# A change to a kernel

A Trainium2 kernel in raw Bass. Each change is traced through the code before it is run; then its result is given, and at the end why.

## The inputs

From the reference program:

~~~python
D_MODEL = 1024
BATCH = 1
SEQ = 512
DEPTH = 2
CHUNK = 64
CONV_W = 4
BR_W = 512
N_BRANCH = 3
DN_HEADS = 4
DN_DK = 128
DN_DV = 128
LRU_W = BR_W
LRU_BLOCKS = 8
LRU_BLK = LRU_W // LRU_BLOCKS
LRU_C = 8.0
LA_HEADS = 8
LA_HD = 64
LA_PAST = 8
LA_BAND = (LA_PAST + 1) * CHUNK
REL_CLIP = 128
MEM_LEN = 256
XA_HEADS = 4
XA_HD = D_MODEL // XA_HEADS
D_FF = 2816
ALPHA = (2 * DEPTH) ** 0.25
BETA = (8 * DEPTH) ** -0.25
LN_EPS = 1e-5
NORM_EPS = 1e-6
NEG_INF = -1e30
SPLITS = (DN_HEADS * DN_DK, DN_HEADS * DN_DK, DN_HEADS * DN_DV, DN_HEADS * DN_DV,
          DN_HEADS, DN_HEADS, LRU_W, LRU_W, LA_HEADS * LA_HD, LA_HEADS * LA_HD,
          LA_HEADS * LA_HD, N_BRANCH * D_MODEL)
N_IN = sum(SPLITS)
kernel_name = "hybrid_deltanet_rglru_chunkattn_deepnorm"
~~~

The reference program's inputs, by name, type and shape:

~~~text
x: float32 [1, 512, 1024]
mem: float32 [1, 256, 1024]
ln_g: float32 [2, 4, 1024]
ln_b: float32 [2, 4, 1024]
ffn_w12: float32 [2, 2, 1024, 5632]
ffn_w3: float32 [2, 2, 2816, 1024]
mix_w_in: float32 [2, 1024, 7688]
dn_conv_w: float32 [2, 4, 1536]
dn_a_log: float32 [2, 4]
dn_dt_bias: float32 [2, 4]
dn_norm_w: float32 [2, 128]
lru_conv_w: float32 [2, 4, 512]
lru_conv_b: float32 [2, 512]
lru_gate_w: float32 [2, 2, 8, 64, 64]
lru_gate_b: float32 [2, 2, 512]
lru_lambda: float32 [2, 512]
la_rel_bias: float32 [2, 8, 257]
w_branch: float32 [2, 3, 512, 1024]
mix_w_out: float32 [2, 1024, 1024]
xa_wq: float32 [2, 1024, 1024]
xa_wkv: float32 [2, 1024, 2048]
xa_wo: float32 [2, 1024, 1024]
~~~

## The kernel

This version passes the check below. Parts that the changes do not touch are left out, as marked.

~~~python
from contextlib import ExitStack, contextmanager
import numpy as np
import concourse.bass as bass
from concourse import mybir
F32 = mybir.dt.float32
F32R = mybir.dt.float32r
ALU = mybir.AluOpType
ACT = mybir.ActivationFunctionType
AX = mybir.AxisListType
P = 128
DEPTH = 2
SEQ = 512
DM = 1024
KD = DM // P
FF = 2816
KF = FF // P
BRW = 512
KB = BRW // P
NBR = 3
HA = 8
HDA = 64
# ... lines 22 to 26 left out
REL = 128
ALPHA = (2 * DEPTH) ** 0.25
LN_EPS = 1e-5
# ... lines 30 to 36 stand in the diff
PHASES = [("ffn_up0", 2 * KF, 2 * KF), ("ffn_down0", KD, 3 * KD), ("att_qk", 2 * KB, 2 * KB),
          ("att_v", CH, CH), ("lru_x", KB, KB), ("lru_g", KB, KB), ("mixer", 16 * HN, 13 * HN), ("mix_out", KD, KD), ("mem_k", KD, KD), ("mem_v", 4, KD),
          ("x_q", KD, KD), ("x_out", KD, KD), ("ffn_up1", 2 * KF, 2 * KF), ("ffn_down1", KD, 3 * KD)]
# ... lines 40 to 45 left out
def mixer_tiles():
    tiles, unit = [], 0
    def add(kind, a, b, at=0, ends=True):
# ... lines 49 to 61 left out
    for d in range(0, KD, 2):
        add("gate", 0, d)
        add("gate", 0, d + 1)
        add("up", 0, d, 0, ends=False)
        add("up", 0, d + 1, KB)
    return tiles
MIXER = mixer_tiles()
# ... lines 69 to 82 stand in the diff
FREE_D, FREE_A = {}, {}
_d = _a = 0
for _name, _tiles, _units in PHASES:
# ... lines 86 to 89 left out
P_LNG, P_LNB = 0, 4 * KD
# ... lines 91 to 99 left out
C_ID, C_CAUSAL, C_FLIP, C_LEVEL = 0, P, 2 * P, 3 * P
# ... lines 101 to 103 left out
        self.sem, self.per_layer, self.start = handle, per_layer, start
    def at(self, layer, n):
        return layer * self.per_layer + (self.start + n)
class StepSignal:
    def __init__(self, handle, steps, rounds):
        self.sem, self.steps, self.rounds, self.next = handle, steps, rounds, 0
    def after(self, layer, rnd, step):
        n = len(self.steps)
        return layer * (n * self.rounds) + rnd * n + (self.steps.index(step) + 1)
    def done(self, ins, step):
        assert self.steps[self.next % len(self.steps)] == step, (step, self.steps[self.next % len(self.steps)])
        self.next += 1
        return ins.then_inc(self.sem, 1)
class Chain:
    def __init__(self, eng, handle):
        self.eng, self.sem, self.base, self.n = eng, handle, 0, 0
    def link(self, ins):
        self.n += 1
        ins.then_inc(self.sem, 1)
        self.eng.wait_ge(self.sem, self.base + self.n)
    @contextmanager
    def loop(self, count, links):
        with self.eng.Fori(0, count) as i:
            base, n = self.base, self.n
            self.base = base + i * links
# ... lines 129 to 146 stand in the diff
           + [f"h{p}" for p in range(KB)] + [f"{x}{p}" for p in range(KB) for x in ("g_arg", "y", "y_lo")])
def trunk(nc, xT, memT, stream, par_d, ba_w_d, gate_w_d, table_d, const_d, ext_d, outT):
    with ExitStack() as ctx:
        def sem(name):
            return ctx.enter_context(nc.semaphore(name))
        def sb(name, shape, dt=F32, scope=ctx):
            return scope.enter_context(nc.sbuf_tensor(name, shape, dt))
# ... lines 154 to 157 left out
        wh = sb("wh", [P, SLOTS, UNIT], F32R)
        wl = sb("wl", [P, SLOTS, UNIT], F32R)
        const = sb("const", [P, CONST])
        par = sb("par", [P, PAR])
        tmp = [sb(f"tmp{n}", [P, SEQ]) for n in range(4)]
        y_sum = sb("y_sum", [P, SEQ])
# ... lines 164 to 170 stand in the diff
        warm = sb("warm", [P, 1])
        with ExitStack() as ffn:
            hh = sb("hh", [P, KF, SEQ], F32R, ffn)
            hl = sb("hl", [P, KF, SEQ], F32R, ffn)
        with ExitStack() as mix:
# ... lines 176 to 181 left out
            with ExitStack() as att:
# ... lines 183 to 185 left out
                bias = sb("bias", [P, HA, 2 * P], F32, att)
# ... lines 187 to 199 left out
            with ExitStack() as dn:
                yah = sb("yah", [P, KB, SEQ], F32R, dn)
                yal = sb("yal", [P, KB, SEQ], F32R, dn)
                with ExitStack() as heads:
                    dt_ = sb("decay", [P, CH, P], F32, heads)
                    mt = sb("mt", [P, CH, P], F32, heads)
                    qk = sb("qk", [P, CH, P], F32, heads)
                    kg = sb("kg", [P, CH, P], F32, heads)
                    kd = sb("kd", [P, CH, P], F32, heads)
                    vk = sb("vk", [P, CH, P], F32, heads)
                    dx = sb("dx", [P, 3, SEQ], F32, heads)
                    dz = sb("dz", [P, 2, SEQ], F32, heads)
                    dc = sb("dc", [P, 3, SEQ], F32, heads)
# ... lines 213 to 233 left out
        os_, tt = eg, dt_
        ident = const[:, C_ID:C_ID + P]
# ... lines 236 to 243 left out
        unit_loaded = [sem(f"unit_loaded{s}") for s in range(SLOTS)]
        hi_step, unit_split, unit_begun = sem("hi_step"), sem("unit_split"), sem("unit_begun")
        consts_set, waited_apart = sem("consts_set"), sem("waited_apart")
# ... lines 247 to 267 left out
        lru_act, lru_dve = StepSignal(sem("lru_act"), LRU_ACT, 1), StepSignal(sem("lru_dve"), LRU_DVE, 1)
# ... lines 269 to 273 left out
        dn_pe, dn_act, dn_dve = (StepSignal(sem(n), steps, HN) for n, steps in (("dn_pe", DN_PE), ("dn_act", DN_ACT), ("dn_dve", DN_DVE)))
# ... lines 275 to 281 left out
        dve_step, act_step = sem("dve_step"), sem("act_step")
        acc = ctx.enter_context(nc.psum_tensor("acc", [P, 4, SEQ], F32))
        aux = ctx.enter_context(nc.psum_tensor("aux", [P, 4, SEQ], F32))
        B4, B5, B6, B7 = (aux[:, n, :] for n in range(4))
        def x_sc(n):
            return tmp[(n % 4) // 2][:, (n % 2) * MEM:(n % 2 + 1) * MEM]
        def tiles(bank):
            bank = bank[:, :]
# ... lines 290 to 296 left out
        def _(sp):
# ... lines 298 to 300 left out
            with sp.Fori(1, ROUNDS) as i:
                for s in range(SLOTS):
                    sp.wait_ge(unit_split, i * SLOTS + (s - SLOTS + 1))
                    sp.dma_start(raw[:, s, :], stream[i * SLOTS + s]).then_inc(unit_loaded[s], 16)
# ... lines 305 to 307 left out
        @block.gpsimd
        def _(pool):
# ... lines 310 to 322 stand in the diff
                pool.tensor_tensor(wl[:, s, :], raw[:, s, :], wh[:, s, :].bitcast(F32), ALU.subtract).then_inc(unit_split, 1)
            for s in range(SLOTS):
                pool.wait_ge(unit_loaded[s], 16)
                split(0, s)
            with pool.Fori(1, ROUNDS) as i:
                for s in range(SLOTS):
                    pool.wait_ge(unit_loaded[s], i * 16 + 16)
                    wait_apart(pool, unit_begun, i * SLOTS + (s - SLOTS + 2))
                    split(i, s)
        @block.tensor
        def _(pe):
            def mm(out, w, x, start=True, stop=True):
                return pe.matmul(out, w, x, start=start, stop=stop, skip_group_check=True)
# ... lines 336 to 343 left out
            def unit(out, s, k_tiles, at, rhs, start, stop, ready=None, begins=True):
                for n, k in enumerate(k_tiles):
                    if ready is not None:
                        ready(k)
                    c = slice((at + n) * P, (at + n + 1) * P)
                    last = three(out, wh[:, s, c], wl[:, s, c], *rhs(k), start and n == 0,
                                 stop and n == len(k_tiles) - 1, begins=begins and n == 0)
                return last
            def of_x(k):
# ... lines 353 to 358 left out
            def simple_tile(l, name, n, ready=None, cols=slice(0, SEQ), rhs=of_x, i=0):
                free_bank(l, name, i * 4 + (n - 3))
                unit_here(l, i * 4 + (UNIT0[name] + n))
                unit(acc[:, n % 4, cols], n % SLOTS, range(KD), 0, rhs, True, True, ready).then_inc(acc_ready.sem, 1)
            def first_four(l, name, norm):
                free_bank(l, name, 0)
                ready = x_ready(l, norm)
                for k in range(KD):
                    ready(k)
                    for n in range(4):
# ... lines 369 to 371 left out
                        last = three(acc[:, n, :], wh[:, n, c], wl[:, n, c], *of_x(k), k == 0, k == KD - 1,
                                     begins=k == (KD - 1 if n else 0))
                        if k == KD - 1:
                            last.then_inc(acc_ready.sem, 1)
            def out_projection(l, name, norm, tile):
# ... lines 377 to 383 left out
                mm(B5, mean_w[:, :], sq_sum[:, :]).then_inc(sums_ready.sem, 1)
# ... lines 385 to 389 left out
            def ffn(l, which, norm):
                up, down = f"ffn_up{which}", f"ffn_down{which}"
# ... lines 392 to 397 left out
                def tile(i, n):
                    parts = [range(0, 8), range(8, 16), range(16, KF)]
# ... lines 400 to 405 left out
            def attention(l):
# ... lines 407 to 433 left out
                for m in range(4):
                    mm(aux[:, m, :], flip, bias[:, 2 * m:2 * m + 2, :]).then_inc(bias_flipped.sem, 1)
# ... lines 436 to 451 left out
                def values(h):
                    bank = acc[HDA * (h % 2):HDA * (h % 2) + HDA, (h // 2) % 2, :]
                    pe.wait_ge(turned_out.sem, turned_out.at(l, CH * (h + 1)))
                    if h % 2 == 0 and h >= 4:
                        pe.wait_ge(yc_lo.sem, yc_lo.at(l, h // 2 - 1))
                    for j in range(CH):
                        last = mm(bank[:, j * P:SEQ], av[:, j, h * HDA:(h + 1) * HDA], pt[:, j, j * P:SEQ],
                                  j == 0, j == CH - 1)
                    last.then_inc(att_out.sem, 1)
                score(0)
                score(1)
                for n in range(HA * CH):
# ... lines 464 to 466 left out
                    if n % CH == CH - 1:
                        values(n // CH)
                pe.wait_ge(yc_lo.sem, yc_lo.at(l, KB))
            def rg_lru(l):
                for n in range(KB):
                    simple_tile(l, "lru_x", n)
# ... lines 473 to 479 stand in the diff
                    if p >= 2:
                        pe.wait_ge(lru_act.sem, lru_act.after(l, 0, f"i{p - 2}"))
                    for g in range(2):
                        mm(aux[:, 2 * (p % 2) + g, :], gate_w[:, g, p, :], lc[:, p, :]).then_inc(lru_gates.sem, 1)
                fill(l, FILL_LRU)
                pe.wait_ge(lru_act.sem, lru_act.after(l, 0, "i3"))
            def ba_product(l):
                pe.wait_ge(mix_par_loaded[1], l * 16 + 16)
# ... lines 488 to 505 stand in the diff
                            pe.wait_ge(freed_d.sem, freed_d.at(l, FREE_D["mixer"] + MIXER_D[t - 4]))
                        else:
                            pe.wait_ge(freed_a.sem, freed_a.at(l, FREE_A["mixer"] + MIXER_A[t - 4]))
# ... lines 509 to 522 stand in the diff
                    def dve(step):
                        pe.wait_ge(dn_dve.sem, dn_dve.after(l, h, step))
# ... lines 525 to 546 stand in the diff
                    for m, bank in enumerate((B7, B5)):
                        if m == 1:
                            act("exp_g")
                            dve("decay_min")
                        for n in range(2):
                            c = 2 * m + n
                            tok = slice(c * P, (c + 1) * P)
                            for part in (1, 0):
# ... lines 555 to 557 left out
                    fill(l, FILL["inv0_turned"])
                    dve("t0")
                    act("kg")
                    dve("kd")
                    for c in range(CH):
# ... lines 563 to 568 stand in the diff
                            dve(f"n{s - 1}")
# ... lines 570 to 576 stand in the diff
                            dve("qk")
                        for c in range(CH):
                            last = mm(tiles(B6)[:, c, :], tiles(tmp[2])[:, c, :], tt[:, c, :])
                        done(last, f"qt{s}")
                        if s < LEVELS - 1:
# ... lines 582 to 587 stand in the diff
                    done(last, "w")
                    act("w")
                    dve("q_dec")
                    for c in range(CH):
                        fill(l, FILL.get(f"v{c}", 0))
# ... lines 593 to 601 left out
                        if c:
                            mm(o, state[:, :], dc[:, 0, c * P:(c + 1) * P], True, False)
                        done(mm(o, vn[:, :], qk[:, c, :], c == 0, True), f"o{c}")
                        if c < CH - 1:
# ... lines 606 to 617 stand in the diff
            def of_y(k):
                if k < KB:
                    return yah[:, k, :], yal[:, k, :]
# ... lines 621 to 641 left out
            def cross_attention(l):
# ... lines 643 to 660 left out
                def values(h):
                    pe.wait_ge(x_turned_out.sem, x_turned_out.at(l, CH * (h + 1)))
                    for m in range(2):
                        if h:
                            pe.wait_ge(xo_lo.sem, xo_lo.at(l, 2 * h + m - 1))
                        for j in range(KM):
                            f = slice((2 * h + m) * P, (2 * h + m + 1) * P)
                            last = mm(acc[:, 2 + m, :], xv[:, j, f], tmp[2 + j][:, :], j == 0, j == KM - 1)
                        last.then_inc(x_att_out.sem, 1)
                score(0)
                score(1)
                for n in range(HX * CH):
                    turn(n)
                    if n + 2 < HX * CH:
                        score(n + 2)
                    if n % CH == CH - 1:
# ... lines 677 to 683 stand in the diff
                attention(l)
                rg_lru(l)
                delta(l)
                merge(l)
                wait_apart(pe, freed_a.sem, freed_a.at(l, FREE_A["mixer"] + MIXER_A[-1]))
# ... lines 689 to 701 left out
        def _(act):
            chain = Chain(act, act_step)
            def fn(out, in_, func, **kw):
                return act.activation(out, in_, func, **kw)
            def tile_ready(l, name, n):
                act.wait_ge(acc_ready.sem, acc_ready.at(l, TILE0[name] + 1) + n)
            def ffn_inner(l, which):
                up = f"ffn_up{which}"
                with act.Fori(0, KF // 2) as i:
                    for m in range(2):
                        tile_ready(l, up, i * 4 + 2 * m)
                        act.wait_ge(freed_d.sem, freed_d.at(l, FREE_D[up] + 2 * m) + i * 4)
                        fn(tmp[0][:, :], acc[:, 2 * m, :], ACT.Tanh, scale=0.5).then_inc(silu_th.sem, 1)
                        act.wait_ge(freed_d.sem, freed_d.at(l, FREE_D[up] + 2 * m + 2) + i * 4)
# ... lines 716 to 723 left out
            def layer_norm(l, norm):
                act.wait_ge(variance.sem, variance.at(l, norm + 1))
                fn(tmp[0][:, :], tmp[3][:, :], ACT.Sqrt, bias=eps_0[:, :]).then_inc(deviation.sem, 1)
                act.wait_ge(par_loaded, l * 16 + 16)
                for d in range(KD):
                    act.wait_ge(centred.sem, centred.at(l, norm * KD + d + 1))
                    c = norm * KD + d
                    fn(xf[:, d, :], xf[:, d, :], ACT.Identity, scale=par[:, P_LNG + c:P_LNG + c + 1],
                       bias=par[:, P_LNB + c:P_LNB + c + 1]).then_inc(affine.sem, 1)
                    act.wait_ge(affine.sem, affine.at(l, norm * KD + d + 1))
                    fn(xh[:, d, :], xf[:, d, :], ACT.Copy).then_inc(x_hi.sem, 1)
            def attention(l):
                for n in range(2 * KB):
                    tile_ready(l, "att_qk", n)
                    dst, scale = (aq[:, n, :], HDA ** -0.5) if n < KB else (ak[:, n - KB, :], 1.0)
                    fn(dst, acc[:, n % 4, :], ACT.Copy, scale=scale).then_inc(freed_a.sem, 1)
# ... lines 740 to 755 left out
                for n in range(HA * CH):
# ... lines 757 to 759 left out
                    fn(s, s, ACT.Exp, bias=neg_max[:, n:n + 1], accum_out=row_sum[:, n:n + 1]).then_inc(exps.sem, 1)
# ... lines 761 to 766 left out
            def rg_lru(l):
                def dve(step):
                    act.wait_ge(lru_dve.sem, lru_dve.after(l, 0, step))
                def own(step):
                    act.wait_ge(lru_act.sem, lru_act.after(l, 0, step))
# ... lines 772 to 781 left out
                fn(lam[:, 2, :], lam[:, 1, :], ACT.Exp, scale=-1.0).then_inc(lam_exp.sem, 1)
                act.wait_ge(lam_ready.sem, lam_ready.at(l, 1))
                for p in range(KB):
                    mixer_tile(l, p)
                    for g, dst in enumerate((lr, li)):
                        act.wait_ge(lru_gates.sem, lru_gates.at(l, 2 * p + g + 1))
                        done(fn(dst[:, p, :], aux[:, 2 * (p % 2) + g, :], ACT.Tanh, scale=0.5,
                                bias=lam[:, 6 + g, p:p + 1]), f"{'ri'[g]}{p}")
                    own(f"r{p}")
                    done(fn(lx[:, p, :], lr[:, p, :], ACT.Exp, scale=lam[:, 4, p:p + 1], bias=lam[:, 4, p:p + 1]), f"a{p}")
                    done(fn(lr[:, p, :], lr[:, p, :], ACT.Tanh, scale=lam[:, 5, p:p + 1], bias=lam[:, 5, p:p + 1]), f"s{p}")
# ... lines 793 to 799 stand in the diff
                    done(fn(tmp[0][:, :], lg[:, p, :], ACT.Square), f"g_sq{p}")
                    dve(f"g_arg{p}")
                    done(fn(tmp[1][:, :], tmp[0][:, :], ACT.Tanh, scale=GELU_IN), f"g_th{p}")
                    dve(f"y{p}")
                    done(fn(ych[:, p, :], tmp[2][:, :], ACT.Copy), f"y_hi{p}")
            def delta_rows(l):
# ... lines 806 to 808 left out
                fn(rows[32:32 + HN, :], B7[32:32 + HN, :], ACT.Tanh, scale=0.5).then_inc(beta_th.sem, 1)
            def mixer_tile(l, t):
                kind, a, b = MIXER[t][:3]
                tile_ready(l, "mixer", t)
                if kind == "proj":
                    if a:
                        act.wait_ge(dn_dve.sem, dn_dve.after(l, a - 1, "conv2"))
# ... lines 816 to 823 left out
                elif a == 0 or b:
                    act.wait_ge(freed_d.sem, freed_d.at(l, FREE_D["mixer"] + MIXER_D[INDEX["up", 1, b - 1 if a else KD - 1]]))
# ... lines 826 to 832 stand in the diff
            def delta(l):
                act.wait_ge(cols_exp.sem, cols_exp.at(l, 1))
                for h in range(HN):
                    def dve(step):
                        act.wait_ge(dn_dve.sem, dn_dve.after(l, h, step))
                    def pe_(step):
# ... lines 839 to 856 stand in the diff
                    done(fn(hc[:, 1, :], hc[:, 1, :], ACT.Exp), "kd_exp")
                    done(fn(hc[:, 0, :], hc[:, 0, :], ACT.Exp), "last_exp")
                    pe_("k_turned")
                    for c in range(CH):
                        last = fn(kg[:, c, :], tiles(B4)[:, c, :], ACT.Identity, scale=cols[:, 2, c, h:h + 1],
                                  bias=eps_0[:, :])
                    done(last, "kg")
                    pe_("v_turned")
                    done(fn(vk[:, :, :], tiles(B6), ACT.Copy, scale=0.5), "vk")
                    pe_("inv0_turned")
                    done(fn(tmp[0][:, :], B4, ACT.Copy), "inv0")
                    for s in range(1, LEVELS):
                        pe_(f"p{s}")
                        done(fn(tmp[2][:, :], B4, ACT.Copy), f"p{s}")
                    pe_("w")
                    done(fn(tmp[2][:, :], B4, ACT.Copy, scale=-1.0), "w")
                    pe_(f"o{CH - 1}")
# ... lines 874 to 882 stand in the diff
                def split(d):
# ... lines 884 to 890 stand in the diff
                split(KD - 2)
                split(KD - 1)
# ... lines 893 to 902 left out
            def cross_attention(l):
                with act.Fori(0, 2) as i:
                    for n in range(4):
                        tile_ready(l, "x_q", i * 4 + n)
                        fn(xq[:, i * 4 + n, :], acc[:, n, :], ACT.Copy, scale=(DM // HX) ** -0.5).then_inc(freed_a.sem, 1)
# ... lines 908 to 965 left out
        def _(dve):
            chain = Chain(dve, dve_step)
            link = chain.link
            tt_, ts_, stt_ = dve.tensor_tensor, dve.tensor_scalar, dve.scalar_tensor_tensor
# ... lines 970 to 973 left out
            def ffn_inner(l, which):
                up = f"ffn_up{which}"
                with dve.Fori(0, KF // 2) as i:
                    for m in range(2):
                        j = i * 2 + m
                        dve.wait_ge(silu_th.sem, silu_th.at(l, which * KF + 1) + j)
                        stt_(tmp[1][:, :], tmp[0][:, :], 1.0, acc[:, 2 * m, :], ALU.add, ALU.mult).then_inc(freed_d.sem, 1)
                        dve.wait_ge(freed_d.sem, freed_d.at(l, FREE_D[up] + 2 * m + 1) + i * 4)
                        tile_ready(l, up, i * 4 + (2 * m + 1))
                        tt_(tmp[2][:, :], tmp[1][:, :], acc[:, 2 * m + 1, :], ALU.mult).then_inc(freed_d.sem, 1)
                        dve.wait_ge(inner_hi.sem, inner_hi.at(l, which * KF + 1) + j)
                        low(hl[:, j, :], tmp[2][:, :], hh[:, j, :]).then_inc(inner_lo.sem, 1)
            def out_projection(l, name, norm, factor, parts=False):
# ... lines 987 to 989 left out
                with dve.Fori(0, KD // 4) as i:
                    for n in range(4):
                        d = i * 4 + n
                        if parts:
                            tt_(xf[:, d, :], xh[:, d, :].bitcast(F32), xl[:, d, :].bitcast(F32), ALU.add).then_inc(x_whole.sem, 1)
                            dve.wait_ge(x_whole.sem, x_whole.at(l, 1) + d)
                        tile_ready(l, name, d)
                        stt_(xf[:, d, :], acc[:, n, :], factor, xf[:, d, :], ALU.mult, ALU.add).then_inc(freed_d.sem, 1)
                        dve.wait_ge(freed_d.sem, freed_d.at(l, FREE_D[name] + 1) + d)
                        wait_apart(dve, y_added.sem, y_added.at(l, norm * KD) + d)
                        tt_(y_sum[:, :], y_sum[:, :], xf[:, d, :], ALU.add).then_inc(y_added.sem, 1)
                        dve.wait_ge(y_sq.sem, y_sq.at(l, norm * KD + 1) + d)
                        wait_apart(dve, sq_added.sem, sq_added.at(l, norm * KD) + d)
                        tt_(sq_sum[:, :], sq_sum[:, :], tmp[3][:, :], ALU.add).then_inc(sq_added.sem, 1)
            def layer_norm(l, norm):
# ... lines 1005 to 1015 left out
                for d in range(KD):
                    link(tt_(xf[:, d, :], xf[:, d, :], tmp[0][:, :], ALU.mult))
                    tt_(xf[:, d, :], xf[:, d, :], tmp[1][:, :], ALU.subtract).then_inc(centred.sem, 1)
# ... lines 1019 to 1032 left out
            def attention(l):
                dve.wait_ge(mix_par_loaded[2], l * 16 + 16)
                dve.tensor_copy(ext[:, 0:P - 1], ext[:, P - 1:P].broadcast_to([HA, P - 1])).then_inc(ext_padded.sem, 1)
                delta_rows(l)
                for m in range(4):
                    dve.wait_ge(bias_flipped.sem, bias_flipped.at(l, 4))
                    dve.tensor_copy(bias[:, 2 * m:2 * m + 2, :], aux[:, m, :].rearrange("p (h k) -> p h k", h=2)).then_inc(bias_copied.sem, 1)
                dve.wait_ge(bias_copied.sem, bias_copied.at(l, 4))
                dve.memset(bias[0:P // 2, :, 3 * P // 2:2 * P], NEG).then_inc(bias_masked.sem, 1)
# ... lines 1042 to 1050 left out
                for n in range(HA * CH):
                    h, i = divmod(n, CH)
                    bank = aux[:, n % 2, :]
# ... lines 1054 to 1060 left out
                    tt_(sc[:, i, near], bank[:, near], bias[:, h, (0 if i else P):2 * P], ALU.add).then_inc(biased.sem, 1)
# ... lines 1062 to 1081 left out
            def rg_lru(l):
                def act_(step):
                    dve.wait_ge(lru_act.sem, lru_act.after(l, 0, step))
                done = lru_dve.done
                def own(step):
                    dve.wait_ge(lru_dve.sem, lru_dve.after(l, 0, step))
# ... lines 1088 to 1090 left out
                tt_(lam[:, 1, :], lam[:, 0, :], lam_p, ALU.max).then_inc(lam_arg.sem, 1)
# ... lines 1092 to 1121 left out
            def delta_rows(l):
# ... lines 1123 to 1127 left out
                tt_(tmp[0][r, :], tmp[0][r, :], row_f, ALU.max).then_inc(row_arg.sem, 1)
# ... lines 1129 to 1140 left out
                dve.tensor_copy(cols[:, 0, :, :], tiles(B6)[:, :, 0:HN]).then_inc(cols_ready.sem, 1)
            drained = [KB]
            def mixer_tile(l, t):
                r, d = MIXER[t][1:3]
                g = INDEX["gate", r, d]
                dve.wait_ge(freed_a.sem, freed_a.at(l, FREE_A["mixer"] + MIXER_A[g]))
                tile_ready(l, "mixer", t)
                gate = gt[:, r - 1 if r else d % 2, :]
                freed = freed_d.at(l, FREE_D["mixer"] + MIXER_D[t])
                if r == 1:
                    stt_(xf[:, d, :], gate, 1.0, acc[:, t % 4, :], ALU.add, ALU.mult).then_inc(freed_d.sem, 1)
                    return
                stt_(gate, gate, 1.0, acc[:, t % 4, :], ALU.add, ALU.mult).then_inc(freed_d.sem, 1)
                dve.wait_ge(freed_d.sem, freed)
                if r == 0:
# ... lines 1156 to 1162 stand in the diff
            def delta(l):
                for h in range(HN):
                    def act_(step):
                        dve.wait_ge(dn_act.sem, dn_act.after(l, h, step))
                    def pe_(step):
                        drain(l, filled_before(h, step))
                        dve.wait_ge(dn_pe.sem, dn_pe.after(l, h, step))
                    def own(step):
                        dve.wait_ge(dn_dve.sem, dn_dve.after(l, h, step))
# ... lines 1172 to 1191 stand in the diff
                        last = ts_(dt_[:, c, :], tiles(B5)[:, c, :], cols[:, 0, c, h:h + 1], 0.0, ALU.subtract, ALU.min)
                    done(last, "decay_min")
                    own("g_last")
                    done(tt_(hc[:, 1, :].rearrange("p (c a) -> p c a", a=1), hc[:, 0, :].rearrange("p (c a) -> p c a", a=1),
# ... lines 1196 to 1227 left out
                    for c in range(CH):
                        pe_(f"v{c}")
                        done(ts_(vn[:, :], B6[:, 0:P], cols[:, 1, c, h:h + 1], None, ALU.mult), f"v{c}")
                        if c < CH - 1:
                            pe_(f"s{c}")
                            if c == 0:
                                done(dve.tensor_copy(state[:, :], B7[:, 0:P]), "s0")
                            else:
                                act_("last_exp")
# ... lines 1237 to 1245 stand in the diff
                    done(stt_(tmp[2][:, :], tmp[2][:, :], par[:, P_NW:P_NW + 1], os_[:, :], ALU.mult, ALU.mult), "y")
                    act_("y_hi")
                    done(low(yal[:, h, :], tmp[2][:, :], yah[:, h, :]), "y_lo")
            def merge(l):
                def low_part(d):
# ... lines 1251 to 1257 stand in the diff
                low_part(KD - 2)
                low_part(KD - 1)
# ... lines 1260 to 1276 left out
                normalise(HX * CH - 1)
                out_low(HX - 1)
# ... lines 1279 to 1285 stand in the diff
                low(xl[:, k, :], xf[:, k, :], xh[:, k, :]).then_inc(x_lo.sem, 1)
            with chain.loop(DEPTH, LAYER_LINKS) as l:
# ... lines 1288 to 1305 left out
def pack(x, mem, ln_g, ln_b, ffn_w12, ffn_w3, mix_w_in, dn_conv_w, dn_a_log, dn_dt_bias, dn_norm_w, lru_conv_w,
         lru_conv_b, lru_gate_w, lru_gate_b, lru_lambda, la_rel_bias, w_branch, mix_w_out, xa_wq, xa_wkv, xa_wo):
    A = np.asarray
# ... lines 1309 to 1325 left out
    for l in range(DEPTH):
# ... lines 1327 to 1329 left out
        def ffn(n):
            up = stationary(A(ffn_w12[l, n]))
# ... lines 1332 to 1338 left out
        for kind, a, b, _, at in MIXER:
# ... lines 1340 to 1365 left out
        for n in range(2 * KB):
            half = slice(64 * (n % 2), 64 * (n % 2) + 64)
# ... lines 1368 to 1377 left out
def kernel(**inputs):
# ... lines 1379 to 1382 left out
    ins = {n: nc.dram_tensor(n, a.shape, mybir.dt.from_np(a.dtype), kind="ExternalInput").ap() for n, a in arrays.items()}
# ... lines 1384 to 1389 left out
~~~

## The check

Each version is built for the chip and then run in the instruction-level simulator with its race detector on. The run must end, and the outputs must be finite and agree with the reference within bounds. A version can fail by a data race, a semaphore race, a deadlock, NaN or inf, wrong values, a read of memory that it has not written, or a refusal by the build. The simulator fills memory that was never written with NaN and refuses most reads of bytes that still belong to an earlier tile.

## Change 1, to the kernel above

~~~diff
--- before.py
+++ after.py
@@ -30,7 +30,7 @@
 NORM_EPS = 1e-6
 NEG = -1e30
 LRU_C = 8.0
-LAYER_LINKS = 217
+LAYER_LINKS = 229
 UNIT = 1024
 SLOTS = 4
 LEVELS = 7
@@ -69,14 +69,17 @@
 MIXER_A = [sum(k[0] != "up" for k in MIXER[:t + 1]) for t in range(len(MIXER))]
 MIXER_D = [sum(k[0] == "up" for k in MIXER[:t + 1]) for t in range(len(MIXER))]
 INDEX = {k[:3]: t for t, k in enumerate(MIXER)}
-FILL_LRU = 4
-FILL = {"norm_sums": 5, "norm_q": 1, "inv0_turned": 3, "qt1": 1, "qt2": 1, "qt3": 1, "qt4": 1, "qt5": 1, "qt6": 1,
-        "v1": 1, "v2": 1, "rms_sums": 2, "rms_rows": 1}
-HALF_TILES = [sum(1 if k[0] == "up" else 2 for k in MIXER[:t + 1]) for t in range(len(MIXER))]
-FILL_END = HALF_TILES[INDEX["gate", 0, 1]]
+PART = 2
+FILL_LRU = 8
+FILL = {"sum_k": 9, "k_turned": 3, "inv0_turned": 6, "rms_sums": 2}
+FILL |= {f"p{s}": 2 for s in range(1, LEVELS)} | {f"qt{s}": 1 for s in range(1, LEVELS)}
+FILL |= {"w": 1, "v1": 1, "v2": 1, "v3": 1}
+PARTS = [(KB if k[0] == "up" else KD) // PART for k in MIXER]
+PARTS_TO = [sum(PARTS[:t + 1]) for t in range(len(MIXER))]
+FILL_END = PARTS_TO[INDEX["gate", 0, 1]]
 def filled_before(h, step):
     at = FILL_ORDER.index(step)
-    return min(FILL_END, 8 + FILL_LRU + h * sum(FILL.values()) + sum(FILL.get(s, 0) for s in FILL_ORDER[:at + 1]))
+    return min(FILL_END, 4 * PARTS[0] + FILL_LRU + h * sum(FILL.values()) + sum(FILL.get(s, 0) for s in FILL_ORDER[:at + 1]))
 OWNER = {"ffn_up0": "d", "ffn_down0": "d", "att_qk": "a", "att_v": "a", "lru_x": "a", "lru_g": "a", "mixer": "both",
          "mix_out": "d", "mem_k": "a", "mem_v": "a", "x_q": "a", "x_out": "d",
          "ffn_up1": "d", "ffn_down1": "d"}
@@ -129,18 +132,18 @@
             yield i
             assert self.n - n == links, f"{self.n - n} links in the loop's body, not {links}"
             self.base, self.n = base, n + count * links
-DN_PE = (["norm_sums", "decay_rows", "norm_q", "norm_k", "k_turned", "v_turned", "a01", "a23", "inv0_turned"]
+DN_PE = (["sum_k", "sum_q", "decay_rows", "k_turned", "v_turned", "a01", "a23", "inv0_turned"]
          + [f"{x}{s}" for s in range(1, LEVELS) for x in (("p", "qt", "q") if s < LEVELS - 1 else ("p", "qt"))]
          + ["w"] + [f"{x}{c}" for c in range(CH) for x in (("v", "o", "s") if c < CH - 1 else ("v", "o"))]
-         + ["rms_sums", "rms_rows"])
+         + ["rms_sums"])
 FILL_ORDER = DN_PE
-DN_ACT = (["th0", "th1", "th2", "sq_q", "sq_k", "norm_std", "exp_g", "decay_exp", "kd_exp", "last_exp", "kg", "vk",
+DN_ACT = (["th1", "th0", "th2", "sq_k", "sq_q", "std_k", "std_q", "exp_g", "decay_exp", "kd_exp", "last_exp", "kg", "vk",
            "inv0"] + [f"p{s}" for s in range(1, LEVELS)] + ["w", "o", "o_sq", "rms_std", "z_th", "y_hi"])
-DN_DVE = (["conv0", "conv1", "conv2", "silu0", "silu1", "silu2", "g_row", "norm_rec", "q_normed", "k_normed",
+DN_DVE = (["conv1", "conv0", "conv2", "silu1", "silu0", "silu2", "g_row", "k_normed", "q_normed",
            "g_last", "decay_min", "kd_arg", "decay", "kd", "m", "qk", "c0", "t0", "q_dec"]
           + [f"{x}{s}" for s in range(1, LEVELS) for x in (("c", "t", "n") if s < LEVELS - 1 else ("c", "t"))]
           + [f"{x}{c}" for c in range(CH) for x in (("v", "s") if c < CH - 1 else ("v",))]
-          + ["rms_rec", "o_normed", "z_gate", "y", "y_lo"])
+          + ["o_normed", "z_gate", "y", "y_lo"])
 LRU_ACT = ([f"{x}{p}" for p in range(KB) for x in ("r", "i", "a", "s")]
            + [f"q{p}" for p in range(KB)] + [f"{x}{p}" for p in range(KB) for x in ("g_sq", "g_th", "y_hi")])
 LRU_DVE = ([f"conv{p}" for p in range(KB)] + [f"{x}{p}" for p in range(KB) for x in ("q", "xi")]
@@ -164,7 +167,6 @@
         sq_sum = sb("sq_sum", [P, SEQ])
         ones = sb("ones", [P, P])
         mean_w = sb("mean_w", [P, P])
-        row_of = sb("row_of", [P, 2, 32])
         eps_rms = sb("eps_rms", [P, 1])
         eps_l2 = sb("eps_l2", [P, 1])
         eps_0 = sb("eps_0", [P, 1])
@@ -310,13 +312,9 @@
             pool.dma_start(const[:, :], const_d).then_inc(const_loaded, 16)
             pool.memset(ones[:, :], 1.0).then_inc(consts_set, 1)
             pool.memset(mean_w[:, :], 1.0 / DM).then_inc(consts_set, 1)
-            pool.memset(row_of[:, :, :], 0.0).then_inc(consts_set, 1)
             pool.memset(eps_rms[:, :], NORM_EPS).then_inc(consts_set, 1)
             pool.memset(eps_l2[:, :], 4 * NORM_EPS).then_inc(consts_set, 1)
             pool.memset(eps_0[:, :], 0.0).then_inc(consts_set, 1)
-            pool.wait_ge(consts_set, 6)
-            for r in range(2):
-                pool.memset(row_of[:, r, r:r + 1], 1.0).then_inc(consts_set, 1)
             def split(i, s):
                 pool.tensor_scalar(wh[:, s, :], raw[:, s, :], 1.0, 0.0, ALU.mult, ALU.add).then_inc(hi_step, 1)
                 pool.wait_ge(hi_step, i * SLOTS + (s + 1))
@@ -473,7 +471,7 @@
                 for n in range(KB):
                     simple_tile(l, "lru_g", n)
                 for p in range(KB):
-                    fill(l, 2)
+                    fill(l, PARTS[0])
                     pe.wait_ge(lru_dve.sem, lru_dve.after(l, 0, f"conv{p}"))
                     if p == 0:
                         pe.wait_ge(mix_par_loaded[0], l * 16 + 16)
@@ -488,18 +486,18 @@
                 for k in range(KD):
                     last = mm(B7[0:64, :], ba_w[:, k, :], xf[:, k, :], k == 0, k == KD - 1)
                 last.then_inc(ba_ready.sem, 1)
-            mixer = [(t, half) for t, k in enumerate(MIXER) for half in range(1 if k[0] == "up" else 2)]
+            mixer = [(t, part) for t in range(len(MIXER)) for part in range(PARTS[t])]
             mixer_at = [0]
-            def fill(l, pieces, branch_a=False):
-                for _ in range(pieces):
+            def fill(l, parts, branch_a=False):
+                for _ in range(parts):
                     if mixer_at[0] == len(mixer):
                         return
-                    t, half = mixer[mixer_at[0]]
+                    t, part = mixer[mixer_at[0]]
                     kind, a, b, u, at = MIXER[t]
                     if (kind, a) == ("up", 0) and not branch_a:
                         return
                     mixer_at[0] += 1
-                    if half == 0:
+                    if part == 0:
                         if t < 4:
                             free_bank(l, "mixer", t - 3)
                         elif MIXER[t - 4][0] == "up":
@@ -509,14 +507,13 @@
                         if at == 0:
                             unit_here(l, UNIT0["mixer"] + u)
                     o = acc[:, t % 4, :]
-                    if kind == "up":
-                        if (a, b) == (1, 0):
-                            pe.wait_ge(lru_dve.sem, lru_dve.after(l, 0, "y_lo3"))
-                        last = unit(o, u % SLOTS, range(KB * a, KB * a + KB), at, of_y, True, True, begins=at == 0)
-                    else:
-                        last = unit(o, u % SLOTS, range(KB * half, KB * half + KB), KB * half, of_x, half == 0,
-                                    half == 1, begins=half == 0)
-                    if kind == "up" or half == 1:
+                    if (kind, a, b, part) == ("up", 1, 0, 0):
+                        pe.wait_ge(lru_dve.sem, lru_dve.after(l, 0, "y_lo3"))
+                    at += part * PART
+                    k = (KB * a if kind == "up" else 0) + part * PART
+                    last = unit(o, u % SLOTS, range(k, k + PART), at, of_y if kind == "up" else of_x, part == 0,
+                                part == PARTS[t] - 1, begins=at == 0)
+                    if part == PARTS[t] - 1:
                         last.then_inc(acc_ready.sem, 1)
             def delta(l):
                 for h in range(HN):
@@ -525,22 +522,19 @@
                     def act(step):
                         pe.wait_ge(dn_act.sem, dn_act.after(l, h, step))
                     done = dn_pe.done
-                    fill(l, FILL["norm_sums"])
+                    fill(l, FILL["sum_k"])
+                    act("sq_k")
+                    done(mm(B7, ones[:, :], tmp[1][:, :]), "sum_k")
                     act("sq_q")
-                    mm(B4[0:32, :], row_of[:, 0, :], tmp[0][:, :], True, False)
-                    act("sq_k")
-                    done(mm(B4[0:32, :], row_of[:, 1, :], tmp[1][:, :], False, True), "norm_sums")
+                    done(mm(B6, ones[:, :], tmp[0][:, :]), "sum_q")
                     dve("g_row")
                     done(mm(B5, ones[0:HN, :], mt[0:HN, :, :]), "decay_rows")
-                    fill(l, FILL["norm_q"])
-                    dve("norm_rec")
-                    for r, bank in enumerate((B6, B7)):
-                        done(mm(bank, ident[0:2, r:r + 1].broadcast_to([2, P]), tmp[3][0:2, :]), ("norm_q", "norm_k")[r])
+                    fill(l, FILL["k_turned"])
                     dve("k_normed")
-                    act("norm_std")
                     for c in range(CH):
                         last = pe.transpose(tiles(B4)[:, c, :], dc[:, 1, c * P:(c + 1) * P], ident)
                     done(last, "k_turned")
+                    act("std_q")
                     for c in range(CH):
                         last = pe.transpose(tiles(B6)[:, c, :], dc[:, 2, c * P:(c + 1) * P], ident)
                     done(last, "v_turned")
@@ -563,6 +557,7 @@
                         last = pe.transpose(tiles(B4)[:, c, :], tt[:, c, :], ident)
                     done(last, "inv0_turned")
                     for s in range(1, LEVELS):
+                        fill(l, FILL[f"p{s}"])
                         dve(f"c{s}")
                         act("inv0" if s == 1 else f"p{s - 1}")
                         if s > 1:
@@ -570,7 +565,7 @@
                         for c in range(CH):
                             last = mm(tiles(B4)[:, c, :], tiles(tmp[1])[:, c, :], tiles(tmp[0])[:, c, :])
                         done(last, f"p{s}")
-                        fill(l, FILL.get(f"qt{s}", 0))
+                        fill(l, FILL[f"qt{s}"])
                         act(f"p{s}")
                         if s == 1:
                             act("vk")
@@ -582,6 +577,7 @@
                             for c in range(CH):
                                 last = mm(tiles(B7)[:, c, :], tt[:, c, :], tiles(tmp[2])[:, c, :])
                             done(last, f"q{s}")
+                    fill(l, FILL["w"])
                     dve(f"t{LEVELS - 1}")
                     for c in range(CH):
                         last = mm(tiles(B4)[:, c, :], kg[:, c, :], tt[:, c, :])
@@ -606,12 +602,9 @@
                             done(mm(B7[:, 0:P], kd[:, c, :], vn[:, :]), f"s{c}")
                     fill(l, FILL["rms_sums"])
                     act("o_sq")
-                    done(mm(B4[0:32, :], row_of[:, 0, :], tmp[3][:, :]), "rms_sums")
-                    fill(l, FILL["rms_rows"])
-                    dve("rms_rec")
-                    done(mm(B7, ident[0:2, 0:1].broadcast_to([2, P]), tmp[0][0:2, :]), "rms_rows")
+                    done(mm(B4, ones[:, :], tmp[3][:, :]), "rms_sums")
             def merge(l):
-                fill(l, 2 * 2, branch_a=False)
+                fill(l, 2 * PARTS[0])
                 wait_apart(pe, dn_dve.sem, dn_dve.after(l, HN - 1, "y_lo"))
                 fill(l, len(mixer), branch_a=True)
                 assert mixer_at[0] == len(mixer)
@@ -677,7 +670,7 @@
                         values(n // CH)
             pe.sem_inc(att_out.sem, 1)
             pe.sem_inc(x_att_out.sem, 1)
-            pe.wait_ge(consts_set, 8)
+            pe.wait_ge(consts_set, 5)
             pe.wait_ge(const_loaded, 16)
             with pe.Fori(0, DEPTH) as l:
                 ffn(l, 0, 0)
@@ -793,7 +786,7 @@
                 for p in range(KB):
                     dve(f"q{p}")
                     done(fn(lr[:, p, :], lr[:, p, :], ACT.Sqrt, scale=0.5, bias=eps_0[:, :]), f"q{p}")
-                drain(l, 8 + FILL_LRU)
+                drain(l, 4 * PARTS[0] + FILL_LRU)
                 for p in range(KB):
                     if p == 0:
                         dve("h3")
@@ -826,7 +819,7 @@
                 fn(gt[:, slot, :], acc[:, t % 4, :], ACT.Tanh, scale=0.5).then_inc(freed_a.sem, 1)
             drained = [KB]
             def drain(l, count):
-                while drained[0] < len(MIXER) and HALF_TILES[drained[0]] <= count:
+                while drained[0] < len(MIXER) and PARTS_TO[drained[0]] <= count:
                     if MIXER[drained[0]][0] != "up":
                         mixer_tile(l, drained[0])
                     drained[0] += 1
@@ -839,18 +832,19 @@
                         drain(l, filled_before(h, step))
                         act.wait_ge(dn_pe.sem, dn_pe.after(l, h, step))
                     done = dn_act.done
-                    for m in range(3):
+                    for m in (1, 0, 2):
                         dve(f"conv{m}")
                         done(fn(tmp[m][:, :], dc[:, m, :], ACT.Tanh, scale=0.5), f"th{m}")
-                    for m, name in enumerate("qk"):
+                    for m, name in ((1, "k"), (0, "q")):
                         dve(f"silu{m}")
                         done(fn(tmp[m][:, :], dc[:, m, :], ACT.Square), f"sq_{name}")
-                    pe_("norm_sums")
-                    dve("silu2")
-                    done(fn(tmp[2][0:32, :], B4[0:32, :], ACT.Sqrt, bias=eps_l2[0:32, :]), "norm_std")
+                    pe_("sum_k")
+                    done(fn(tmp[1][:, :], B7, ACT.Sqrt, bias=eps_l2[:, :]), "std_k")
+                    pe_("sum_q")
+                    done(fn(tmp[0][:, :], B6, ACT.Sqrt, bias=eps_l2[:, :]), "std_q")
                     pe_("decay_rows")
                     done(fn(eg[:, :], B5, ACT.Exp), "exp_g")
-                    drain(l, filled_before(h, "norm_q"))
+                    drain(l, filled_before(h, "k_turned"))
                     dve("decay_min")
                     done(fn(dt_[:, :, :], dt_[:, :, :], ACT.Exp), "decay_exp")
                     dve("kd_arg")
@@ -874,9 +868,8 @@
                     done(fn(os_[:, :], B5, ACT.Copy, scale=0.5), "o")
                     done(fn(tmp[3][:, :], B5, ACT.Square), "o_sq")
                     pe_("rms_sums")
-                    done(fn(tmp[1][0:32, :], B4[0:32, :], ACT.Sqrt, scale=1.0 / P, bias=eps_rms[0:32, :]), "rms_std")
+                    done(fn(tmp[1][:, :], B4, ACT.Sqrt, scale=1.0 / P, bias=eps_rms[:, :]), "rms_std")
                     done(fn(tmp[2][:, :], dz[:, h % 2, :], ACT.Tanh, scale=0.5), "z_th")
-                    drain(l, filled_before(h, "rms_rows"))
                     dve("y")
                     done(fn(yah[:, h, :], tmp[2][:, :], ACT.Copy), "y_hi")
             def merge(l):
@@ -884,7 +877,7 @@
                     act.wait_ge(merged.sem, merged.at(l, d + 1))
                     fn(mh[:, d, :], xf[:, d, :], ACT.Copy).then_inc(merged_hi.sem, 1)
                 for d in range(0, KD, 2):
-                    drain(l, HALF_TILES[INDEX["gate", 0, d + 1]])
+                    drain(l, PARTS_TO[INDEX["gate", 0, d + 1]])
                     if d:
                         split(d - 2)
                         split(d - 1)
@@ -1156,7 +1149,7 @@
                     dve.wait_ge(partial.sem, partial.at(l, d + 1))
                 tt_(xf[:, d, :], xf[:, d, :], gate, ALU.add).then_inc((partial if r else merged).sem, 1)
             def drain(l, count):
-                while drained[0] < len(MIXER) and HALF_TILES[drained[0]] <= count:
+                while drained[0] < len(MIXER) and PARTS_TO[drained[0]] <= count:
                     if MIXER[drained[0]][0] == "up":
                         mixer_tile(l, drained[0])
                     drained[0] += 1
@@ -1172,20 +1165,20 @@
                     done = dn_dve.done
                     def wide(x):
                         return x.rearrange("p (a b) -> p a b", a=1).broadcast_to([P, CH, P])
-                    for m in range(3):
+                    for m in (1, 0, 2):
                         dve.wait_ge(freed_a.sem, freed_a.at(l, FREE_A["mixer"] + MIXER_A[INDEX["proj", h, m]]))
                         done(conv(dc[:, m, :], dx[:, m, :], lambda tap: col(12 * h + P_CW + 4 * m + tap)), f"conv{m}")
-                    for m in range(3):
+                    for m in (1, 0, 2):
                         act_(f"th{m}")
                         done(stt_(dc[:, m, :], tmp[m][:, :], 1.0, dc[:, m, :], ALU.add, ALU.mult), f"silu{m}")
                     done(ts_(mt[0:HN, :, :].rearrange("p c m -> p (c m)"), rows[0:HN, :], const[0:HN, h:h + 1], None, ALU.mult), "g_row")
-                    drain(l, filled_before(h, "norm_sums"))
-                    act_("norm_std")
-                    done(dve.reciprocal(tmp[3][0:32, :], tmp[2][0:32, :]), "norm_rec")
-                    pe_("norm_q")
-                    done(stt_(dc[:, 0, :], dc[:, 0, :], float(P) ** -0.5, B6, ALU.mult, ALU.mult), "q_normed")
-                    pe_("norm_k")
-                    done(tt_(dc[:, 1, :], dc[:, 1, :], B7, ALU.mult), "k_normed")
+                    drain(l, filled_before(h, "sum_k"))
+                    act_("std_k")
+                    link(dve.reciprocal(tmp[1][:, :], tmp[1][:, :]))
+                    done(tt_(dc[:, 1, :], dc[:, 1, :], tmp[1][:, :], ALU.mult), "k_normed")
+                    act_("std_q")
+                    link(dve.reciprocal(tmp[0][:, :], tmp[0][:, :]))
+                    done(stt_(dc[:, 0, :], dc[:, 0, :], float(P) ** -0.5, tmp[0][:, :], ALU.mult, ALU.mult), "q_normed")
                     act_("exp_g")
                     done(dve.tensor_copy(hc[:, 0, :].rearrange("p (c a) -> p c a", a=1), tiles(B5)[:, :, P - 1:P]), "g_last")
                     for c in range(CH):
@@ -1237,9 +1230,8 @@
                                 done(stt_(state[:, :], state[:, :], hc[:, 0, c:c + 1], B7[:, 0:P], ALU.mult, ALU.add), f"s{c}")
                     drain(l, filled_before(h, "rms_sums"))
                     act_("rms_std")
-                    done(dve.reciprocal(tmp[0][0:32, :], tmp[1][0:32, :]), "rms_rec")
-                    pe_("rms_rows")
-                    done(tt_(os_[:, :], os_[:, :], B7, ALU.mult), "o_normed")
+                    link(dve.reciprocal(tmp[1][:, :], tmp[1][:, :]))
+                    done(tt_(os_[:, :], os_[:, :], tmp[1][:, :], ALU.mult), "o_normed")
                     act_("z_th")
                     done(stt_(tmp[2][:, :], tmp[2][:, :], 1.0, dz[:, h % 2, :], ALU.add, ALU.mult), "z_gate")
                     own("z_gate")
@@ -1251,7 +1243,7 @@
                     dve.wait_ge(merged_hi.sem, merged_hi.at(l, d + 1))
                     low(ml[:, d, :], xf[:, d, :], mh[:, d, :]).then_inc(merged_lo.sem, 1)
                 for d in range(0, KD, 2):
-                    drain(l, HALF_TILES[INDEX["up", 0, d + 1]])
+                    drain(l, PARTS_TO[INDEX["up", 0, d + 1]])
                     if d:
                         low_part(d - 2)
                         low_part(d - 1)
@@ -1279,7 +1271,7 @@
             dve.sem_inc(freed_d.sem, 4)
             dve.sem_inc(y_added.sem, 1)
             dve.sem_inc(sq_added.sem, 1)
-            dve.wait_ge(consts_set, 8)
+            dve.wait_ge(consts_set, 5)
             dve.wait_ge(const_loaded, 16)
             for k in range(KD):
                 dve.wait_ge(x_hi.sem, k + 1)
~~~

### Trace

1. Hunks in order.
- `LAYER_LINKS` 217 to 229.
- `HALF_TILES` becomes `PARTS`/`PARTS_TO`, with new `FILL`, `FILL_LRU` and `filled_before`.
- `DN_PE`, `DN_ACT` and `DN_DVE` are re-listed. The k steps now precede the q steps, and the row steps of the norms (`norm_q`, `norm_k`, `norm_rec`, `rms_rec`, `rms_rows`) are gone.
- `row_of` and its memsets are removed, so `consts_set` counts to 5.
- PE `rg_lru` and `fill`: parts of two k-tiles, banks `acc[:, t % 4]`.
- PE `delta`: `sum_k` into B7, `sum_q` into B6, moved waits, more fills, `rms_sums` over all of B4.
- PE `merge`: `fill(l, 2 * PARTS[0])`.
- ACT: order 1, 0, 2; `std_k` from B7 into `tmp[1]`, `std_q` from B6 into `tmp[0]`; `rms_std` on 128 partitions; drains in parts.
- DVE: same order; `link(reciprocal)` followed by the products; `consts_set` 5.

2. Link count. The new `link(...)` calls are one for k, one for q and one for rms. That is 3 per head and 12 over 4 heads, and 217 + 12 = 229. This agrees with the assertion in `Chain.loop`.

3. Constants. The remaining memsets that increment are `ones`, `mean_w`, `eps_rms`, `eps_l2` and `eps_0`, five in all. PE and DVE both wait for 5. The removed `pool.wait_ge(consts_set, 6)` guarded only the `row_of` columns. Closed.

4. Parts arithmetic. A proj or gate has 8/2 = 4 parts and an up has 4/2 = 2. `FILL` sums to 9+3+6+2 = 20, plus 12 for the p steps, 6 for the qt steps, and 4 for w and v1 to v3, giving 42. The counts at the head starts are 24, 66, 108 and 150. The old counts 12, 32, 52 and 72 in halves equal 24, 64, 104 and 144 parts. Each head's projections are therefore at least as far along as before. With 64 tiles (40 of 4 parts, 24 of 2) the total is 208. The tail `gate, gate, up, up` takes 48, so `FILL_END` = 160 + 8 = 168, below 24 + 4*42 = 192. `fill` stops at `("up", 0)` without `branch_a`, which matches the `min`.

5. `fill` body. For a gate, parts 0 to 3 give `at` 0, 2, 4, 6 and k ranges 0-1, 2-3, 4-5, 6-7. Start is on part 0 and stop on part 3. For an up with `at` = KB, parts give `at` 4 and 6, and `begins` is false both times. `unit_here` is tested before `at += part * PART`, so it sees the original value. One begin per unit remains, and `acc_ready` rises once per tile, on the last part. Closed.

6. Can the fills deadlock? ACT and DVE drain before each PE wait. The largest entry of `FILL`, 9 parts, can start a tile at offset 8 that needs the bank of tile t-4. ACT reaches the `sum_k` drain after tanh and square steps that need only DVE. DVE reaches its own drain after `g_row`, which needs only those tanh steps. In the middle, while the count is below `FILL_END`, DVE's `qt{s}` drain is one part past ACT's `p{s}` drain (for s below 6 it stands at DVE's wait on `q{s}`). An up takes two parts itself, so its preceding gate is already inside ACT's count. At v3 the count is w+3, and ACT drains up to `o3` before waiting on it. No cycle appears in the printed lines. The exact tile order is in lines left out.

7. PSUM reuse at the head's start. `sum_k` overwrites B7, whose last reader was DVE's `s2` in the previous head. PE waits for `sq_k`, which follows `silu1` of this head, later in DVE order. `sum_q` overwrites B6, last read by `v3`, and is covered the same way. For head 0, the wait for `i3` ends the lru gate reads.

8. PSUM reuse after the norms. `k_turned` writes B4, last read by the previous `rms_std`, which precedes `sq_k` on ACT. `v_turned` writes B6 after `act("std_q")`, which is the read of B6. The product loop then writes B7. ACT read it in `std_k`, and `dve("k_normed")` follows `act_("std_k")`. The banks close.

9. SBUF scratch. ACT overwrites `tmp[1]` after `pe_("sum_k")` and `tmp[0]` after `pe_("sum_q")`, so PE has finished reading each. Each reciprocal is linked before its product, which meets the Trainium skill's VectorE warning that DRAIN does not make a same-engine read-after-write safe. The rms path waits for `rms_std`, then links. `ones` as a 128 by 128 operand gives every partition the sum, and `eps_l2[:, :]` and `eps_rms[:, :]` are fully written. Closed.

10. Who orders `dc[:, 0, :]`, the normalised q? The old DVE order was `"q_normed", "k_normed"`, so PE's `dve("k_normed")` at the head of the turns covered both. The new list is `"k_normed", "q_normed"`. `StepSignal.after` uses `steps.index(step) + 1`: conv 3, silu 6, g_row 7, k_normed 8, q_normed 9. For head 0 PE waits for 8, while q needs 9.

11. PE's later waits before `a01`. After `k_turned` comes `act("std_q")`, then `v_turned`, then `for m, bank in enumerate((B7, B5)):`. At m = 0 nothing is waited for in the printed lines. At m = 1, `dve("decay_min")` comes after q_normed and does cover it. `std_q` is only the input to DVE's `link(dve.reciprocal(tmp[0]...))` and to the in-place `stt_(dc[:, 0, :], ...)`, so its completion precedes the write of q.

12. Does `a01` read `dc[:, 0]`? The loop covers two chunks with `for part in (1, 0)`. That is two chunks by two products of 128 columns, exactly one bank, and the results feed both `m` and `qk`. Part 1 is k with k and part 0 is k with q, which needs q in `dc[:, 0]` before `q_dec`. The operand lines 555 to 557 are left out. They are unchanged, and the old code needed no separate q wait, so one there is improbable but not excluded.

13. First trip, h = 0, m = 0, n = 0. PE may issue part 0 on `dc[:, 0, 0:128]` while DVE is still in the reciprocal or in the in-place multiply by `float(P) ** -0.5`. PE and DVE are separate streams ordered only by semaphores, so nothing orders this read with the write. The same holds for n = 1 and for every later head. Stale q might also give wrong values, but the unordered pair exists on any schedule and the detector sees it first.

14. Weighing. Links, constants, parts, fills, banks and scratch close. The one open place is the swapped `k_normed`/`q_normed` order with PE still waiting only for `k_normed` before `a01`. The forecast is a data race between DVE's write of `dc[:, 0, :]` and PE's read in `a01`, with the hidden operand lines as the remaining doubt.

Verdict before the run: it fails with a data race (chance of passing: 23 in 100).

### Result

The version failed with a data race.

~~~text
RaceCondition: Single-core race (core 0)
WRITE(dc) without proper synchronization with prior op READ(dc) which is PE instruction #2463, but this WRITE is only synchronized with PE instructions through #2434.
Prior Instruction I-2165 :  PE Matmult out=[dt.float32@aux_set+1664:[[2048, 128], [1, 128]]] in=[dt.float32@dc_set:[[1536, 128], [1, 128]], dt.float32@dc_set+512:[[1536, 128], [1, 128]]] start_tensor_calc=True stop_tensor_calc=True tile_size=(128, 128) tile_position=(0, 0) 
Current Instruction I-9443 : DVE TensorScalarPtr wait:S[dve_step]>=R[DVE_tmp_9440] out=[dt.float32@dc_set:[[1536, 128], [1, 512]]] in=[dt.float32@dc_set:[[1536, 128], [1, 512]], 0.08838834764831845, dt.float32@tmp0_set:[[512, 128], [1, 512]]] op0=AluOpType.mult reverse0=False op1=AluOpType.mult reverse1=False apply_transpose=False is_tensor_scalar_addr=False is_scalar_tensor_tensor=True is_tensor_tensor_scan=False negate_second_output=False  update:S[dn_dve]++1
~~~

## Trying a fix

Steps 10 to 13 found it. The prior PE Matmult reads `dc_set`, columns 0 to 127, into B7 (`aux_set+1664`); the DVE write scaled by 0.08838834764831845 is `q_normed`. PE waited only for `k_normed`. It needs `q_normed` before the `(B7, B5)` loop; `k_turned` does not.

~~~diff
--- before.py
+++ after.py
@@ -539,4 +539,5 @@
                         last = pe.transpose(tiles(B6)[:, c, :], dc[:, 2, c * P:(c + 1) * P], ident)
                     done(last, "v_turned")
+                    dve("q_normed")
                     for m, bank in enumerate((B7, B5)):
                         if m == 1:
~~~

The wait puts every product of `a01` and `a23` after the write of `dc[:, 0, :]`, in each head. DVE reaches `q_normed` through `std_q`, which needs only `sum_q`, and PE issues that earlier, so no cycle arises. No step or link is added, so 229 stands. The turns of k and v still start before q is normalised. The doubt left is a later fault, in the denser fills or in left-out lines, that this race hid. Chance of passing: 84 in 100.

The patched version passed the check.

The run confirms the wait and shows no fault behind it; it was not made on a chip. The patch cures the race. It gives up the overlap of q's scaling with products of chunks 0 and 1 that need no q. A wait directly before the first product that reads q would keep that overlap only for products issued ahead of it, since PE runs its matmuls in order; lines 555 to 557, which settle which product comes first, are left out. Two "only"s are too strong: PE also waited at `act("std_q")`, and `std_q` also follows ACT's `drain(l, filled_before(h, step))`.

## Why change 1 failed

By the Trainium skill's overview ("The Big Picture"), engines run in parallel and synchronise only through semaphores, so a count reached by one step proves nothing about a later step of the same engine. Before the change, `"q_normed", "k_normed"` let PE's `dve("k_normed")` cover both writes. `act("std_q")` proves only that DVE's input is ready. On a chip PE could read unscaled or half-scaled q; how often was not measured.

The trace in hindsight. The trace's forecast was right. Steps 10, 11 and 13 decided it. Step 12 rested on left-out operand lines, and the message settles that q is read there; it does not show which value of `part` reads q, so step 12's assignment of the parts stays unconfirmed. Step 6's words "DVE's `qt{s}` drain is one part past ACT's `p{s}` drain" agree with `FILL`, which gives each `qt` step one part, but the printed lines show only ACT's `pe_(f"p{s}")`; a DVE wait on a `qt` step would stand in the lines left out. Step 6's claim that DVE's way to `g_row` "needs only those tanh steps" is too strong: the printed code also waits for `freed_a` of the head's projections before each `conv{m}`. The patched version leaves the fills as they were, and its pass settles that they do not deadlock.

To carry over. When a change reverses two steps of one counting semaphore, find every wait on the step that used to be later and check whether it also protected the other step's buffer; a wait on the input of that other step does not replace it.
